# A change to a kernel

A Trainium2 kernel in raw Bass. Each change is traced through the code before it is run; then its result is given, and at the end why.

## The inputs

From the reference program:

~~~python
D_MODEL = 1024
BATCH = 1
SEQ = 2048
DEPTH = 1
DEC_BATCH = 8
DEC_SEQ = 8
PAST_LEN = 4096
PAGE_SIZE = 128
HEAD_DIM = 64
N_HEADS = D_MODEL // HEAD_DIM
SWA_HEADS = N_HEADS // 2
GDN_HEADS = N_HEADS - SWA_HEADS
SWA_KV_HEADS = 2
GQA_GROUP = SWA_HEADS // SWA_KV_HEADS
WINDOW = 128
ATTN_SCALE = HEAD_DIM ** -0.5
GDN_DK = HEAD_DIM
GDN_DV = HEAD_DIM
CONV_W = 4
GDN_CHUNK = 64
N_GROUPS = 8
EXPERTS_PER_GROUP = 8
N_EXPERTS = N_GROUPS * EXPERTS_PER_GROUP
TOP_K_IN_GROUP = 2
D_EXPERT = D_MODEL // 4
MOE_BLOCK = 128
EPS = 1e-6
SWA_Q = SWA_HEADS * HEAD_DIM
SWA_KV = SWA_KV_HEADS * HEAD_DIM
GDN_QK = GDN_HEADS * GDN_DK
GDN_V = GDN_HEADS * GDN_DV
GDN_CONV_CH = 2 * GDN_QK + GDN_V
D_MIX = SWA_Q + GDN_V
IN_SPLITS = (SWA_Q,
             SWA_Q + SWA_KV,
             SWA_Q + 2 * SWA_KV,
             SWA_Q + 2 * SWA_KV + GDN_CONV_CH,
             SWA_Q + 2 * SWA_KV + GDN_CONV_CH + GDN_V,
             SWA_Q + 2 * SWA_KV + GDN_CONV_CH + GDN_V + GDN_HEADS)
~~~

The reference program's inputs, by name, type and shape:

~~~text
x_prompt: float32 [1, 2048, 1024]
x_sample: float32 [8, 8, 1024]
cache_swa_k: float32 [1, 8, 128, 2, 64]
cache_swa_v: float32 [1, 8, 128, 2, 64]
state_gdn_conv: float32 [1, 8, 3, 1536]
state_gdn: float32 [1, 8, 8, 64, 64]
norm_mix: float32 [1, 1024]
w_in: float32 [1, 1024, 2832]
swa_sinks: float32 [1, 8]
gdn_conv_w: float32 [1, 4, 1536]
gdn_A_log: float32 [1, 8]
gdn_dt_bias: float32 [1, 8]
gdn_norm_w: float32 [1, 64]
w_out: float32 [1, 1024, 1024]
norm_ffn: float32 [1, 1024]
w_router_group: float32 [1, 1024, 8]
b_router_group: float32 [1, 8]
w_router_expert: float32 [1, 1024, 64]
b_router_expert: float32 [1, 8, 8]
w_exp_gate: float32 [1, 64, 1024, 256]
w_exp_up: float32 [1, 64, 1024, 256]
w_exp_down: float32 [1, 64, 256, 1024]
norm_final: float32 [1024]
~~~

## The kernel

This version passes the check below. Parts that the changes do not touch are left out, as marked.

~~~python
import math
from contextlib import ExitStack
import numpy as np
import concourse.bass as bass
from concourse import mybir
F32 = mybir.dt.float32
I32 = mybir.dt.int32
U32 = mybir.dt.uint32
ALU = mybir.AluOpType
ACT = mybir.ActivationFunctionType
AX = mybir.AxisListType.X
P = 128
D = 1024
SEQ = 2048
NT = SEQ // P
ABSENT = 1 << 20
DB, DT = 8, 8
# ... lines 18 to 20 left out
H = 8
HD = 64
KVH = 2
W = 128
CW = 4
CC = 3 * H * HD
QKV = H * HD + 2 * KVH * HD
ZAB = H * HD + 2 * H
DIN = QKV + CC + ZAB
KC = D // P
NG, EPG = 8, 8
NE = NG * EPG
NR = NG + NE
DE = D // 4
# ... lines 35 to 40 left out
PLACES = TILES
# ... lines 42 to 46 left out
def constants():
# ... lines 48 to 71 left out
    row = np.arange(P)
    seq = 2 * np.arange(DB // 2)[None, :] + row[:, None] // HD
    key, tok = np.arange(W + NS), row % DT
    at = key[None, None, :] - W
# ... lines 76 to 85 left out
    room = PLACES * P * np.arange(NE)
# ... lines 87 to 99 left out
ROUTE_MIX = ROUTE["live"].stop
# ... lines 101 to 103 left out
        self.eng, self.sem, self.base, self.n = eng, sem, 0, 0
# ... lines 105 to 114 left out
    def sb(self, name, shape, dt=F32):
        return self.enter_context(self.nc.sbuf_tensor(self.prefix + name, shape, dt))
# ... lines 117 to 145 left out
def rows(ap, i, n=P):
    return ap[bass.ds(i * P, n), :]
class Count:
    def __init__(self, sem, n=1, short=None):
        self.sem, self.n = sem, n
        self.short = n if short is None else short
    def after(self, eng, t, k=None):
        if t >= 0:
            here = self.short if t == SAMPLES else self.n
            lost = self.n - self.short if t > SAMPLES else 0
            eng.wait_ge(self.sem, self.n * t - lost + (here if k is None else min(k, here)))
def project_in(nc, A, S, room_out):
# ... lines 158 to 177 stand in the diff
        return NJ * s + sum(1 for i in range(min(n, NJ)) if job_at(s, i)[0])
    xs = A["x_sample"].rearrange("b t d -> (b t) d")
    xp = A["x_prompt"][0]
    w_in = A["w_in"][0].rearrange("(c p) n -> p c n", p=P)
    with Phase(nc, "p1_") as ctx:
        sb, sem = ctx.sb, ctx.sem
        on = Once(ctx)
        two = range(2)
        def count(name, n=1):
            return Count(sem(name), n)
# ... lines 188 to 190 left out
        heads, rscale = sb("heads", [P, 2, 32]), sb("rscale", [P, 1])
# ... lines 192 to 204 left out
        s_ext = room_x[:, 3 * D - 12 * DB * (DT + CW - 1):].rearrange("p (c b t) -> p c b t", c=12, b=DB)
# ... lines 206 to 209 left out
        ss, ms, rstd = ([sb(f"{n}{b}", [P, 1]) for b in two] for n in ("ss", "ms", "rstd"))
        xt = [sb("xt0", [P, KC, SN]), room_out[:, KC * H * HD:].rearrange("p (c n) -> p c n", c=KC)]
# ... lines 212 to 219 stand in the diff
        win = [sb(f"win{b}", [P, SN]) for b in two]
        zst, vst = [sb(f"zst{b}", [P, H * HD]) for b in two], [sb(f"vst{b}", [P, KVH * HD]) for b in two]
        us = sb("us", [P, 3, H * HD])
        kvst = [us[:, b, :] for b in range(3)]
        last_k = win[1]
        kp, last3 = sb("kp", [P, KVH * HD]), sb("last3", [(CW - 1) * CC // P, P])
# ... lines 226 to 236 stand in the diff
        turned, xt_vec, xt_act = count("turned", 2), count("xt_vec"), count("xt_act")
        acc_done = count("acc_done")
        freed_act, freed_vec = count("freed_act"), count("freed_vec")
        tail_kept = count("tail_kept")
# ... lines 241 to 252 stand in the diff
                  (WV, WAB, "qkv", WC)]
        MOVES = sum(max(lo, 512 * g) < min(hi, 512 * (g + 1)) for g in range(6) for lo, hi, _, _ in PIECES)
# ... lines 255 to 257 left out
        def columns(lo, hi):
            if WZ <= lo and hi <= WV:
                return w_gate[:, :, lo - WZ:hi - WZ]
            assert hi <= WZ or lo >= WV
            return w[:, :, lo:hi] if hi <= WZ else w[:, :, lo - H * HD:hi - H * HD]
        def freed(eng, n):
            if n >= 0:
                before = sum(ON_ACT[i] for i in range(n + 1))
                if ON_ACT[n]:
                    eng.wait_ge(freed_act.sem, before)
# ... lines 268 to 274 stand in the diff
                if t >= 4:
                    turned.after(sp, t - 4 if t < 6 else t - 2)
                sp.dma_start(x_at(t)[0:n_rows(t)], rows(xp, t) if t < NT else xs).then_inc(
# ... lines 278 to 285 left out
            at, wd = LOADS[0]
            sp.dma_start(columns(at, at + wd), w_in[:, :, SOURCE[at]:SOURCE[at] + wd]).then_inc(w_loaded[at], 16)
            sp.dma_start(taps_in, A["gdn_conv_w"][0].rearrange("k (c p) -> (k c) p", p=P)).then_inc(on["w_conv_in"], 16)
            sp.dma_start(rscale[:], A["c_rscale"]).then_inc(on["later_in"], 16)
            sp.dma_start(heads[:].rearrange("p u h -> p (u h)"), A["c_heads"]).then_inc(on["later_in"], 16)
            sp.dma_start(y[:, 0:2, :].rearrange("p c (b j) -> p (c b) j", b=4), A["cache_swa_k"][0].rearrange("b j h d -> j b (h d)")
# ... lines 292 to 302 stand in the diff
            sp.dma_start(conv_s[:, 0:CW - 1, :], A["state_gdn_conv"][0]).then_inc(on["misc_out"], 16)
            sp.wait_ge(on["cache_turned"], 2)
            sp.dma_start(S["kct"], y[:, 2:4, :].rearrange("p c n -> p (c n)")).then_inc(on["cache_out"], 16)
            sp.wait_ge(on["zeroed"], 1)
            for n in two:
                sp.dma_start(S["ak"][n][:, 0:W], zero[:]).then_inc(on["misc_out"], 16)
            sp.dma_start(S["av"][0:W, :], zero[:]).then_inc(on["misc_out"], 16)
            ids = S["ids"].rearrange("r c -> (r c)").rearrange("(p n) -> p n", p=P)
            for n in range(9):
                sp.dma_start(ids[:, 121 * n:121 * (n + 1)], zero[:, 0:121]).then_inc(on["misc_out"], 16)
# ... lines 313 to 328 left out
            def store_mixed():
# ... lines 330 to 337 left out
                for u in two:
                    sp.dma_start(S["kv"][SEQ:NTOK, 512 * u:512 * (u + 1)], s_kv[u * NS:(u + 1) * NS]).then_inc(on["s_out"], 16)
            def root_chain(s, step):
                if step == 0:
                    sums_kept.after(sp, s)
                    for g in range(4):
                        sp.dma_start(S["sums"][s, g], sums[32 * g:32 * g + 4]).then_inc(on["sums_out"], 16)
                elif step == 1:
                    sp.wait_ge(on["sums_out"], 64 * (s + 1))
                    sp.dma_start(roots[:], S["sums"][s].rearrange("g h (b n) -> (g h b) n", b=8)
                                 ).then_inc(on["roots_in"], 16)
                elif step == 2:
# ... lines 350 to 368 stand in the diff
                    if s == ST - 1 and n == 1:
# ... lines 370 to 391 stand in the diff
                        freed(sp, index(s, n))
                        if m < 4:
                            sp.dma_start(S["aq"][:, m, cols], win[b][:]).then_inc(win_out[b], 16)
                        else:
                            at = slice(W + s * SN, W + (s + 1) * SN)
# ... lines 397 to 399 left out
                    if kind == "gate":
                        t = 4 * s + k
                        freed(sp, index(s, n))
                        sp.dma_start(rows(S["z"], t), zst[t % 2][:]).then_inc(z_out[t % 2], 16)
                    if kind == "values":
# ... lines 405 to 425 stand in the diff
            sp.wait_ge(on["cache_out"], 16)
            sp.wait_ge(on["s_out"], 16 * 6)
            sp.wait_ge(kq_out, 16 * 8 * ST)
            for b in two:
                sp.wait_ge(win_out[b], 16 * sum(3 if m == 4 else 1 for s in range(ST) for m in range(5)
                                                if win_users(s, m) % 2 == b))
                sp.wait_ge(z_out[b], 16 * (NT - len(LATER)) // 2)
                sp.wait_ge(v_out[b], 16 * NT // 2)
            for b in range(3):
                sp.wait_ge(kv_out[b], 16 * len(range(b, 8 * ST, 3)))
# ... lines 436 to 473 left out
        def _(act):
# ... lines 475 to 488 left out
            def fill(s, i, c, job):
# ... lines 490 to 495 left out
                nc.scalar.copy(ext[q % 3][:, 0:CW - 1], tails[:, c, :]).then_inc(on["tail_taken"], 1)
                acc_done.after(act, job)
                nc.scalar.copy(ext[q % 3][:, CW - 1:], ps[:, job % 4, :]).then_inc(freed_act.sem, 1)
                act.wait_ge(on["tail_taken"], q + 1)
                freed(act, job)
                nc.scalar.copy(tails[:, c, :], ext[q % 3][:, SN:]).then_inc(tail_kept.sem, 1)
            def tanh(q, c):
                summed_taps.after(act, q)
                silu_done.after(act, q - 2)
                nc.scalar.activation(th[q % 2][:], y[:, c, :], ACT.Tanh, scale=0.5).then_inc(tanh_done.sem, 1)
# ... lines 506 to 512 stand in the diff
                act.wait_ge(v_out[b], 16 * (t // 2))
                nc.scalar.copy(vst[b][:], ps[:, job % 4, 0:KVH * HD])
                nc.scalar.copy(ab[:, t, :], ps[:, job % 4, KVH * HD:KVH * HD + 2 * H]).then_inc(freed_act.sem, 1)
            def back(s, k):
                at = 8 * s + k
                back_turned.after(act, at)
                act.wait_ge(kv_out[at % 3], 16 * (at // 3))
                if s == ST - 1:
                    act.wait_ge(on["us_out"], 16 * MOVES)
                    act.wait_ge(on["ab_in"], 16)
                nc.scalar.mul(kvst[at % 3], ps[:, BACK_BANK[k % 3], :], 0.5).then_inc(back_act.sem, 1)
            def turned_sample(step):
                act.wait_ge(on["s_turns"], step + 1)
                eight = ps[:, 7, :].rearrange("p (c b t) -> p c b t", b=DB, t=DT)
                if step == 0:
# ... lines 528 to 531 left out
                    nc.scalar.copy(s_ak, ps[:, 7, 7 * NS:]).then_inc(on["s_turned"], 1)
# ... lines 533 to 546 left out
            def sample_sums():
                act.wait_ge(on["s_sums"], 1)
                nc.scalar.copy(s_root, ps[0:NS, 7, 0:2 * H]).then_inc(on["s_sums_kept"], 1)
            def sample_back():
                act.wait_ge(on["s_backs"], 1)
                nc.scalar.copy(s_kv[0:NS], ps[0:NS, 7, :]).then_inc(on["s_back_kept"], 1)
# ... lines 553 to 557 left out
            for s in range(ST):
                for n in range(NJ + 1):
                    job = index(s, n)
                    kind, k = job_at(s, n)
                    before, kb = JOBS[n - 1] if n else ("", 0)
                    if n in SQUARE_AT and 4 * s + 4 + SQUARE_AT[n] < TILES:
                        square(4 * s + 4 + SQUARE_AT[n])
                    if n in TURN_AT and 4 * s + 4 + TURN_AT[n] < TILES:
                        evacuate_x(4 * s + 4 + TURN_AT[n])
                    if s == ST - 1 and n in TURNED_AT:
# ... lines 568 to 575 stand in the diff
                        sample_back()
                    if s == ST - 1 and n in SAMPLE_AT and SAMPLE_AT[n] < 2:
                        g = SAMPLE_AT[n]
                        act.wait_ge(on["sampled"], g + 1)
                        for b in range(3):
                            act.wait_ge(kv_out[b], 16 * len(range(b, 8 * s, 3)))
                        if g == 0:
# ... lines 583 to 585 left out
                            nc.scalar.copy(us[NS:P, 0, :], ps[NS:P, 7, :]).then_inc(on["us_ready"], 1)
                        else:
                            nc.scalar.copy(us[:, 1, :], ps[:, 7, :]).then_inc(on["us_ready"], 1)
                    if kind == "conv":
                        fill(s, n, k, job)
                    if s == 0 and n == 1:
                        act.wait_ge(on["cache_turns"], 2)
                        nc.scalar.copy(y[:, 3, :], ps[:, 7, :]).then_inc(on["cache_turned"], 1)
                    if before == "conv":
# ... lines 595 to 616 stand in the diff
            def norm(t):
                b, r = t % 2, n_rows(t)
# ... lines 619 to 625 left out
            def convolve(s, i, c, job):
# ... lines 627 to 634 left out
                for k in range(1, CW):
                    taps_own.after(dve, q, k)
                    ins = stt(y[:, c, :], src[:, k:k + SN], w_conv[:, c, k:k + 1], y[:, c, :], ALU.mult, ALU.add)
                    ins.then_inc(summed_taps.sem if k == CW - 1 else taps_own.sem, 1)
            def silu(q, c):
                tanh_done.after(dve, q)
                stt(y[:, c, :], th[q % 2][:], 1.0, y[:, c, :], ALU.add, ALU.mult).then_inc(silu_done.sem, 1)
            def window(s, m, job):
                b = win_users(s, m) % 2
# ... lines 644 to 658 stand in the diff
                back_turned.after(dve, at)
                dve.wait_ge(kv_out[at % 3], 16 * (at // 3))
                nc.vector.tensor_copy(kvst[at % 3], ps[:, BACK_BANK[k % 3], :]).then_inc(back_vec.sem, 1)
# ... lines 662 to 668 stand in the diff
                nc.vector.tensor_scalar_mul(xg[:, :, H:], ab[:, :, H:], -1.0).then_inc(on["xg_ready"], 1)
                dve.wait_ge(on["xg_ready"], 2)
                stt(eg, xg, -1.0, xg, ALU.mult, ALU.max).then_inc(on["abs_ready"], 1)
            def gate_rates():
                dve.wait_ge(on["log_ready"], 1)
                stt(eg, xg, 0.0, eg, ALU.max, ALU.add).then_inc(on["soft_ready"], 1)
                dve.wait_ge(on["soft_ready"], 1)
                dve.wait_ge(on["rate_ready"], 1)
                stt(gb[:, :, 0:H], eg[:, :, 0:H], -1.0, bc(log_rate[:], [P, TILES, H], 1), ALU.mult, ALU.mult
                    ).then_inc(on["gb_ready"], 1)
                nc.vector.tensor_scalar_mul(gb[:, :, 2 * H:], eg[:, :, H:], -1.0).then_inc(on["gb_ready"], 1)
# ... lines 680 to 697 left out
            def sample_wide():
                dve.wait_ge(on["s_rooted"], 1)
                for u in (1, 0):
                    nc.vector.tensor_copy(s_wide[u], bc(s_root[:, u * H:(u + 1) * H], [NS, H, HD], 2)).then_inc(on["s_widened"], 1)
            def sample_scale():
                for u in (1, 0):
                    dve.wait_ge(on["s_spread"], 2 - u)
                    four = s_y[:, 4 * u:4 * u + 4, :].rearrange("p c t -> p (c t)")
                    nc.vector.tensor_tensor(four, four, ps[:, 7, 256 * u:256 * u + 256], ALU.mult).then_inc(on["s_scaled"], 1)
            dve.wait_ge(on["consts_in"], 48)
            norm(0)
            for t in range(4):
# ... lines 710 to 716 left out
            for s in range(ST):
                for n in range(NJ + 1):
                    job = index(s, n)
                    kind, k = job_at(s, n)
                    before, kb = JOBS[n - 1] if n else ("", 0)
                    if n in NORM_AT and 4 * s + 4 + NORM_AT[n] < TILES:
                        norm(4 * s + 4 + NORM_AT[n])
                    if n in TURN_AT and 4 * s + 4 + TURN_AT[n] < TILES:
# ... lines 725 to 735 stand in the diff
                        for b in range(3):
                            dve.wait_ge(kv_out[b], 16 * len(range(b, 8 * s, 3)))
                        nc.vector.tensor_copy(us[0:NS, 2, :], ps[0:NS, 7, :]).then_inc(on["us_ready"], 1)
                        wd = DIN - 5 * 512
                        nc.vector.tensor_copy(us[NS:P, 2, 0:wd], ps[NS:P, 7, 0:wd]).then_inc(on["us_ready"], 1)
                    if s == 0 and n == 4:
                        dve.wait_ge(on["cache_out"], 16)
                    if kind == "conv":
                        convolve(s, n, k, job)
                    if s == 0 and n == 1:
                        dve.wait_ge(on["cache_turns"], 1)
# ... lines 747 to 770 stand in the diff
            def turn(t):
                r = n_rows(t)
                normed.after(pe, t)
                if t >= 8 and t % 4 == 0:
                    back_vec.after(pe, t - 5)
# ... lines 776 to 781 left out
            def channels(s, at, job, first):
                if first:
                    pe.wait_ge(w_loaded[max(a for a, wd in LOADS if a <= at)], 16)
# ... lines 785 to 789 left out
            def tokens(s, j, at, wd, job, first):
                if first:
                    pe.wait_ge(w_loaded[at], 32 if at == WV else 16)
                freed(pe, job - 4)
                for c in range(KC):
                    ins = mm(ps[:, job % 4, 0:wd], xt[s % 2][:, c, j * P:(j + 1) * P], columns(at, at + wd)[:, c],
                             start=(c == 0), stop=(c == KC - 1))
                ins.then_inc(acc_done.sem, 1)
            def add_squares(s, u):
                sq_done.after(pe, 8 * s + 7 - 4 * u)
# ... lines 800 to 806 stand in the diff
                if k < 4:
                    silu_done.after(pe, 12 * s + 11)
                else:
                    scaled.after(pe, 2 * s)
                if k == 0:
                    back_vec.after(pe, 4 * s - 1)
                elif k < 3:
                    (xt_vec if k == 1 else xt_act).after(pe, min(4 * s + 7, TILES - 1))
                elif k < 7:
                    back_act.after(pe, 4 * s + k - 3)
                else:
                    back_vec.after(pe, 4 * s + k - 7)
                if s == ST - 1:
                    pe.wait_ge(on["s_back_kept"], 2)
                j = k % 4
                for c in range(4):
                    ins = tr(ps[:, BACK_BANK[k % 3], c * P:(c + 1) * P], y[:, (8 if k < 4 else 4) + c, j * P:(j + 1) * P], ident[:])
                ins.then_inc(back_turned.sem, 1)
# ... lines 825 to 886 left out
            tr(ps[:, 6, 0:CW * CC // P], taps_in, ident[0:CW * CC // P, 0:CW * CC // P]).then_inc(on["taps_turned"], 1)
            for s in range(ST):
                xt_vec.after(pe, 4 * s + 3)
                xt_act.after(pe, 4 * s + 3)
                for n in range(NJ + 1):
                    job = index(s, n)
                    if n in TURN_AT and 4 * s + 4 + TURN_AT[n] < TILES:
                        turn(4 * s + 4 + TURN_AT[n])
                    if n in SUMS_AT:
                        add_squares(s, SUMS_AT[n])
                    if s == ST - 1 and n in SAMPLE_AT:
                        sample(SAMPLE_AT[n])
                    if s == ST - 1 and n in TURNED_AT:
# ... lines 900 to 913 stand in the diff
                        tr(ps[0:(CW - 1) * CC // P, 6, P:2 * P], tails[:].rearrange("p c t -> p (c t)"), ident[:]
                           ).then_inc(on["kp_turned"], 1)
# ... lines 916 to 924 left out
                    kind, k = job_at(s, n)
                    if kind:
# ... lines 927 to 930 left out
                        else:
                            at, wd = (WZ, H * HD) if kind == "gate" else (WV, KVH * HD + 2 * H)
                            tokens(s, k, at, wd, job, s == 0)
class Signal:
    def __init__(self, sem, n, ahead=1):
        self.sem, self.n, self.ahead = sem, n, ahead
    def back(self, i, d):
        return self.n * (i + (1 + self.ahead - d))
# ... lines 939 to 957 left out
        self.sums, self.tops = sums[:, 0:n], cut(tops, 0, (n, NG + 1))
# ... lines 959 to 964 left out
        self.both = cut(both, 0, (n + 1, NE))
        self.bias, self.route = bias, route
# ... lines 967 to 1030 left out
    both = c.both.rearrange("p t e -> p (t e)")
    mm(out[:, 0:(n + 1) * NE], upto[:], both, start=True, stop=False)
    for d in range(1, n + 1):
        ins = mm(out[:, d * NE:(n + 1) * NE], ones[:], both[:, 0:(n + 1 - d) * NE], start=False, stop=(d == n))
    return ins
def mix_prompt(nc, A, S, O, K):
    GH, KV = H * HD, KVH * HD
    NL = len(STEPS)
    NQ, SI = NT + 1, SAMPLES
    with Phase(nc, "p3_") as ctx:
        sb, sem = ctx.sb, ctx.sem
        on = Once(ctx)
        two = range(2)
        def count(name, n=1, short=None):
            return Count(sem(name), n, short)
# ... lines 1046 to 1053 left out
        upto, after, ones = (sb(n, [P, P]) for n in ("upto", "after", "ones"))
# ... lines 1055 to 1063 left out
        kv = [sb(f"kv{b}", [P, 2, H, HD]) for b in two]
# ... lines 1065 to 1068 left out
        th = sb("th", [P, H, HD])
# ... lines 1070 to 1105 left out
        bias, route = keys_flat[:, 6 * NE:6 * NE + NR], keys_flat[:, 6 * NE + NR:6 * NE + NR + ROUTE_MIX]
# ... lines 1107 to 1118 left out
        ps = ctx.psum([P, 8, 512], "ps")
# ... lines 1120 to 1167 left out
        for name, cache, at in (("k", A["cache_swa_k"], GH), ("v", A["cache_swa_v"], GH + KV)):
# ... lines 1169 to 1397 left out
        def _(act):
            def four(bank):
                return ps[:, bank, :].rearrange("p (h t) -> p h t", h=4)
            def pair_decays(t):
                if t == SI:
# ... lines 1403 to 1405 left out
                    src, bias = ps[:, 2:4, :].rearrange("p a (h t) -> p (a h) t", h=4), gates[:, NT, 2 * H:]
                else:
                    limited.after(act, t)
                    src, bias = dec, g_bias[:, data(t), :]
# ... lines 1410 to 1572 left out
            for t in range(NQ):
                front, back, far = t + 1 < NQ, t > 0, t > 1
# ... lines 1575 to 1610 left out
        def _(dve):
# ... lines 1612 to 1666 left out
            def sample_terms():
                b = SI % 2
                scale = bc(es[0:NS, 0:H], [NS, H, HD], 2)
# ... lines 1670 to 1687 left out
            def state_terms(t):
# ... lines 1689 to 1692 left out
                scale = bc(e_up[:, data(t), :].rearrange("p (m a) -> p a m", a=2), [P, 2, 4, HD], 3)
# ... lines 1694 to 1787 left out
            def window_output(t):
                pv_done.after(dve, t)
                proj_done.after(dve, t - 2)
                if t == SI:
                    heads = ps[:, 7, 0:4 * NS].rearrange("p (b j a t) -> p a j b t", b=DB, j=2, a=2)
# ... lines 1793 to 1847 left out
            sums = ps[:, 6, 0:NT * H].rearrange("p (t h) -> p t h", t=NT)
# ... lines 1849 to 1864 left out
            for g in two:
                heads = slice(4 * g, 4 * g + 4)
# ... lines 1867 to 1869 left out
            for t in range(NQ):
                front, back, far = t + 1 < NQ, t > 0, t > 1
# ... lines 1872 to 1953 left out
        def _(pe):
            mm, tr = nc.tensor.matmul, nc.tensor.transpose
            def pair_sums(t):
# ... lines 1957 to 1966 left out
                for k in range(4):
                    for n in two:
                        row = n * HD + 4 * data(t) + k
# ... lines 1970 to 2100 left out
            def scores(t, g):
# ... lines 2102 to 2109 left out
                if t == SI:
                    flat = aq[b][:].rearrange("p m t -> p (m t)")
                    for d in range(4 * g, 4 * g + 4):
                        for v in two:
                            row, at = 64 * (d % 2) + 32 * v, d // 2 % 2 * (W + NS)
# ... lines 2115 to 2262 left out
            for t in range(NQ):
                front, back, far = t + 1 < NQ, t > 0, t > 1
# ... lines 2265 to 2353 left out
def moe(nc, A, S, O, K):
# ... lines 2355 to 2359 left out
    wg, wu, wd = A["w_exp_gate"][0], A["w_exp_up"][0], A["w_exp_down"][0]
    yp = O["y_prompt"][0]
    ys = O["y_sample"].rearrange("b t d -> (b t) d")
    with Phase(nc, "p5_") as ctx:
        sb, sem = ctx.sb, ctx.sem
        on = Once(ctx)
# ... lines 2366 to 2371 left out
        two = range(2)
# ... lines 2373 to 2390 left out
        th = [cut(y_arena, b * DE, (DE,)) for b in two]
# ... lines 2392 to 2403 left out
        bias = work[:, 8 * D:8 * D + NR]
# ... lines 2405 to 2434 left out
        ps = ctx.psum([P, 8, 512])
        gate_in, up_in, down_in = ([sem(f"{n}{b}_in") for b in ring] for n in ("gate", "up", "down"))
# ... lines 2437 to 2528 left out
        def _(pool):
# ... lines 2530 to 2542 left out
            def gather_listed(j, b, arrived):
# ... lines 2544 to 2547 left out
                def step(k):
# ... lines 2549 to 2604 left out
            def step(i, b):
# ... lines 2606 to 2631 left out
        def _(act):
            act.wait_ge(on["shifted"], 1)
            nc.scalar.activation(last.ex, last.ex, ACT.Exp).then_inc(on["exps"], 1)
            def gate(j, b):
                act.wait_ge(gu_done.sem, gu_done.all(j))
                act.wait_ge(mid_ready.sem, mid_ready.back(j, 2))
                nc.scalar.activation(th[b], ps[:, 2 + b, 0:DE], ACT.Tanh, scale=0.5).then_inc(th_ready.sem, 1)
# ... lines 2639 to 2683 left out
        def _(dve):
# ... lines 2685 to 2736 left out
            step, k = 1, 0
            while step < NE:
                own(nc.vector.tensor_copy(cum[1 - k][:, 0:step], cum[k][:, 0:step]))
                own(tt(cum[1 - k][:, step:], cum[k][:, step:], cum[k][:, 0:NE - step], ALU.add))
                step, k = 2 * step, 1 - k
# ... lines 2742 to 2758 left out
            def gate(j, b):
                dve.wait_ge(th_ready.sem, th_ready.all(j))
                dve.wait_ge(midt_ready.sem, midt_ready.back(j, 2))
                nc.vector.scalar_tensor_tensor(mid[b], th[b], 1.0, ps[:, 2 + b, 0:DE], ALU.add, ALU.mult
                                               ).then_inc(mid_own.sem, 1)
                dve.wait_ge(mid_own.sem, mid_own.all(j))
                nc.vector.scalar_tensor_tensor(mid[b], mid[b], 0.5, ps[:, 2 + b, DE:], ALU.mult, ALU.mult
                                               ).then_inc(mid_ready.sem, 1)
# ... lines 2767 to 2805 left out
            def scale(t):
                c, o, r = t % len(kept), t % OB, n_rows(t)
                dve.wait_ge(on["rs_ready"], t + 1)
                nc.vector.scalar_tensor_tensor(out[o][0:r], out[o][0:r], rs[c][0:r], gain[0:r], ALU.mult, ALU.mult
                                               ).then_inc(on["out_ready"], 1)
# ... lines 2811 to 2904 left out
def build(nc, A, O):
    S = scratch(nc)
    with Phase(nc, "k_") as keep:
        room = keep.sb("room", [P, KC * D])
        project_in(nc, A, S, room)
        K = {"room": room, "ident": keep.sb("ident", [P, P])}
# ... lines 2911 to 2925 left out
def kernel(**inputs):
# ... lines 2927 to 2934 left out
    for name, a in named.items():
        arrays[f"in_{name}"] = a
        A[name] = nc.dram_tensor(f"in_{name}", a.shape, mybir.dt.from_np(a.dtype), kind="ExternalInput").ap()
# ... lines 2938 to 2942 left out
~~~

## The check

Each version is built for the chip and then run in the instruction-level simulator with its race detector on. The run must end, and the outputs must be finite and agree with the reference within bounds. A version can fail by a data race, a semaphore race, a deadlock, NaN or inf, wrong values, a read of memory that it has not written, or a refusal by the build. The simulator fills memory that was never written with NaN and refuses most reads of bytes that still belong to an earlier tile.

## Change 1, to the kernel above

~~~diff
--- before.py
+++ after.py
@@ -158,20 +158,27 @@
     WK, WC, WZ, WV = H * HD, H * HD + KVH * HD, H * HD + KVH * HD + CC, 2 * H * HD + KVH * HD + CC
     WAB = WV + KVH * HD
     ST, SN = 4, SEQ // 4
-    JOBS = [("conv", c) for c in (4, 5, 6, 7, 0, 1, 2, 3, 8, 9, 10, 11)] + [("window", m) for m in range(5)]
-    JOBS += [("values", 0), ("gate", 0), ("values", 1), ("values", 2), ("gate", 1), ("values", 3), ("gate", 2), ("gate", 3)]
+    WINDOWS = (4, 0, 1, 2, 3)
+    JOBS = [("conv", c) for c in (4, 5, 6, 7, 0, 1, 2, 3, 8, 9, 10, 11)] + [("values", k) for k in range(4)]
+    JOBS += [("window", m) for m in WINDOWS] + [("gate", k) for k in range(4)]
     NJ = len(JOBS)
     TURN_AT, SQUARE_AT, NORM_AT = {2: 0, 4: 1, 6: 2, 8: 3}, {0: 0, 2: 1, 4: 2, 6: 3}, {1: 0, 3: 1, 5: 2, 7: 3}
     SQUARES = {2: (0,), 3: (1,), 4: (2,), 5: (3,), 8: (4, 5), 9: (6, 7)}
-    SUMS_AT, KEEP_AT, KEYS_AT, QUERIES_AT, BACK_AT = {7: 1, 11: 0}, 12, 18, 20, 17
-    ROOTS = {13: 0, 14: 1, 15: 2, 16: 3, 19: 4}
+    SUMS_AT, KEEP_AT, SCALE_AT = {7: 1, 11: 0}, 11, 17
+    STORE_AT = {18: (0, 1), 19: (2, 3)}
+    ROOTS = {11: (0,), 12: (1,), 16: (2, 3)}
+    BACKS = {17 + k: (k,) for k in range(8)}
+    LAST_BACKS = {17 + k: (2 * k, 2 * k + 1) for k in range(4)}
     SAMPLE_AT, LAST_AT = {3: 0, 4: 1, 5: 2}, 18
-    TURNED_AT, CONV_AT, SAMPLE_SUMS_AT, WIDE_AT, SAMPLE_BACK_AT = {6: 0, 7: 1, 8: 2}, 9, 13, 14, 17
-    LAST_VALUES = JOBS.index(("values", 3))
+    TURNED_AT, CONV_AT, SAMPLE_SUMS_AT, WIDE_AT, SAMPLE_BACK_AT = {6: 0, 7: 1, 8: 2}, 9, 11, 12, 16
+    SPREAD_AT, SAMPLE_SCALE_AT, MIXED_AT = 15, 14, 17
+    LAST_VALUES, FIRST_WINDOW = JOBS.index(("values", 3)), JOBS.index(("window", WINDOWS[0]))
     BACK_BANK = [7, 4, 5]
     LATER = [("gate", k) for k in range(4)]
     def job_at(s, n):
         return JOBS[n] if n < NJ and not (s == ST - 1 and JOBS[n] in LATER) else ("", 0)
+    def backs_at(s, n):
+        return (LAST_BACKS if s == ST - 1 else BACKS).get(n, ())
     ORDER = [job_at(s, n)[0] for s in range(ST) for n in range(NJ) if job_at(s, n)[0]]
     ON_ACT = [k in ("conv", "values") for k in ORDER]
     def index(s, n):
@@ -212,8 +219,9 @@
         ext = [sb(f"ext{b}", [P, CW - 1 + SN]) for b in range(3)]
         tails = sb("tails", [P, CC // P, CW - 1])
         y = sb("y", [P, CC // P, SN])
-        th = [sb(f"th{b}", [P, SN]) for b in two]
-        yy = [sb(f"yy{b}", [P, SN]) for b in range(4)]
+        room = sb("th", [P, 2 * SN])
+        th = [room[:, b * SN:(b + 1) * SN] for b in two]
+        yy = sb("yy", [P, 4, SN])
         sums = sb("sums", [P, SN])
         roots = sb("roots", [P, SN // 8])
         spread = sb("spread", [P, 4, SN])
@@ -226,11 +234,10 @@
         ab = sb("ab", [P, TILES, 2 * H])
         log_rate, shift = sb("log_rate", [P, H]), sb("shift", [P, H])
         TH = TILES * H
-        room = spread[:].rearrange("p a n -> p (a n)")
         xg, eg, gb = (room[:, at:at + k * TH].rearrange("p (t h) -> p t h", t=TILES)
                       for at, k in ((0, 2), (2 * TH, 2), (4 * TH, 3)))
         zero = sb("zero", [P, P])
-        taps_in = th[0][0:CW * CC // P, 0:P]
+        taps_in = room[0:CW * CC // P, 0:P]
         ps = ctx.psum([P, 8, 512])
         x_in = [sem(f"x{b}_in") for b in two]
         squared, rooted, normed = count("squared"), count("rooted"), count("normed")
@@ -241,12 +248,12 @@
         summed_taps, tanh_done, silu_done, sq_done = (count(n) for n in ("summed_taps", "tanh_done", "silu_done", "sq_done"))
         taps_own = count("taps_own", 3)
         sums_done, sums_kept, scaled = count("sums_done"), count("sums_kept"), count("scaled", 4)
-        spread_in = count("spread_in", 32)
+        keys_spread, queries_spread = count("keys_spread", 32), count("queries_spread", 32)
         back_turned, back_act, back_vec = count("back_turned"), count("back_act"), count("back_vec")
         win_out, z_out, v_out = ([sem(f"{n}{b}_out") for b in two] for n in ("win", "z", "v"))
         kv_out = [sem(f"kv{b}_out") for b in range(3)]
         kq_out = sem("kq_out")
-        LOADS = [(WC + 512, 512), (WC, 512), (WC + 1024, 512), (0, 640), (WZ, 512), (WV, 144)]
+        LOADS = [(WC + 512, 512), (WC, 512), (WC + 1024, 512), (WV, 144), (0, 640), (WZ, 512)]
         SOURCE = {0: 0, WC: QKV, WC + 512: QKV + 512, WC + 1024: QKV + 1024, WZ: QKV + CC}
         w_loaded = {at: sem(f"w{at}_in") for at, _ in LOADS}
         PIECES = [(0, H * HD, "qkv", 0), (WK, WC, "qkv", WK), (WC, WZ, "conv", 0), (WZ, WV, "z", 0),
@@ -268,7 +275,7 @@
                 else:
                     eng.wait_ge(freed_vec.sem, n + 1 - before)
         def win_users(s, m):
-            return 5 * s + m
+            return 5 * s + WINDOWS.index(m)
         @block.sync
         def _(sp):
             def load_x(t):
@@ -292,11 +299,13 @@
                          ).then_inc(on["cache_in"], 16)
             load_x(4)
             load_x(5)
-            for at, wd in LOADS[1:5]:
-                sp.dma_start(columns(at, at + wd), w_in[:, :, SOURCE[at]:SOURCE[at] + wd]).then_inc(w_loaded[at], 16)
-            sp.dma_start(columns(WV, WAB), w_in[:, :, QKV - KVH * HD:QKV]).then_inc(w_loaded[WV], 16)
-            with nc.allow_non_contiguous_dma(reason="16 gate columns of each row"):
-                sp.dma_start(columns(WAB, DIN), w_in[:, :, DIN - 2 * H:]).then_inc(w_loaded[WV], 16)
+            for at, wd in LOADS[1:]:
+                if at == WV:
+                    sp.dma_start(columns(WV, WAB), w_in[:, :, QKV - KVH * HD:QKV]).then_inc(w_loaded[WV], 16)
+                    with nc.allow_non_contiguous_dma(reason="16 gate columns of each row"):
+                        sp.dma_start(columns(WAB, DIN), w_in[:, :, DIN - 2 * H:]).then_inc(w_loaded[WV], 16)
+                else:
+                    sp.dma_start(columns(at, at + wd), w_in[:, :, SOURCE[at]:SOURCE[at] + wd]).then_inc(w_loaded[at], 16)
             sp.dma_start(log_rate[:], A["gdn_A_log"].to_broadcast([P, H])).then_inc(on["gates_in"], 16)
             sp.dma_start(shift[:], A["gdn_dt_bias"].to_broadcast([P, H])).then_inc(on["gates_in"], 16)
             conv_s = S["conv_s"].rearrange("(b t) n -> b t n", b=DB)
@@ -350,19 +359,17 @@
                     sp.wait_ge(on["root_own"], 3 * s + 3)
                     sp.dma_start(S["roots"][s].rearrange("g h (b n) -> (g h b) n", b=8), roots[:]
                                  ).then_inc(on["roots_out"], 16)
-                elif step == 3:
+                else:
                     sp.wait_ge(on["roots_out"], 16 * (s + 1))
                     scaled.after(sp, 2 * s - 1)
-                    spread_roots(s, 1)
-                else:
-                    scaled.after(sp, 2 * s)
-                    spread_roots(s, 0)
-            def spread_roots(s, u):
+                    spread_roots(s, 1, spread, keys_spread)
+                    spread_roots(s, 0, yy, queries_spread)
+            def spread_roots(s, u, to, landed):
                 for a in two:
                     h = 2 * u + a
-                    sp.dma_start(spread[a * HD:(a + 1) * HD],
+                    sp.dma_start(to[a * HD:(a + 1) * HD],
                                  S["roots"][s, :, h:h + 1, :].rearrange("g o n -> o g n").to_broadcast([HD, 4, SN])
-                                 ).then_inc(spread_in.sem, 16)
+                                 ).then_inc(landed.sem, 16)
             for s in range(ST):
                 cols = slice(s * SN, (s + 1) * SN)
                 for n in range(NJ + 1):
@@ -370,22 +377,34 @@
                         load_rows()
                     if s == ST - 1 and n == 10:
                         store_samples()
-                    if s == ST - 1 and n == BACK_AT + 5:
+                    if s == ST - 1 and n == MIXED_AT:
                         store_mixed()
                     if n in TURN_AT:
                         t = 4 * (s + 1) + TURN_AT[n] + 2
                         if t < TILES:
                             load_x(t)
-                    if n in ROOTS:
-                        root_chain(s, ROOTS[n])
-                    if KEYS_AT < n <= KEYS_AT + 4:
-                        c = n - KEYS_AT - 1
+                    for step in ROOTS.get(n, ()):
+                        root_chain(s, step)
+                    for c in STORE_AT.get(n, ()):
                         scaled.after(sp, 2 * s, c + 1)
                         sp.dma_start(S["kq"][:, c, 0, cols], y[:, 4 + c, :]).then_inc(kq_out, 16)
-                    if QUERIES_AT < n <= QUERIES_AT + 4:
-                        c = n - QUERIES_AT - 1
+                    for c in STORE_AT.get(n, ()):
                         scaled.after(sp, 2 * s + 1, c + 1)
                         sp.dma_start(S["kq"][:, c, 1, cols], y[:, c, :]).then_inc(kq_out, 16)
+                    if s == ST - 1 and n == LAST_AT + 1:
+                        sp.wait_ge(on["gb_ready"], 3)
+                        sp.dma_start(S["gb"].rearrange("(n p) c -> p n c", p=P), gb).then_inc(on["gb_out"], 16)
+                        sp.wait_ge(on["kp_ready"], 1)
+                        sp.dma_start(S["kp"], kp[:]).then_inc(on["misc_out"], 16)
+                        sp.dma_start(S["last3"], last3[:]).then_inc(on["misc_out"], 16)
+                    for k in backs_at(s, n):
+                        at, tile = 8 * s + k, 4 * s + k % 4
+                        col = slice(H * HD, 2 * H * HD) if k < 4 else slice(0, H * HD)
+                        if k < 4:
+                            back_act.after(sp, 4 * s + k)
+                        else:
+                            back_vec.after(sp, 4 * s + k - 4)
+                        sp.dma_start(rows(S["kv"], tile)[:, col], kvst[at % 3]).then_inc(kv_out[at % 3], 16)
                     kind, k = job_at(s, n)
                     if kind == "window":
                         m, b = k, win_users(s, k) % 2
@@ -405,21 +424,6 @@
                         t = 4 * s + k
                         freed(sp, index(s, n))
                         sp.dma_start(S["av"][W + t * P:W + (t + 1) * P, :], vst[t % 2][:]).then_inc(v_out[t % 2], 16)
-                    if s == ST - 1 and n == LAST_VALUES + 2:
-                        sp.wait_ge(on["gb_ready"], 3)
-                        sp.dma_start(S["gb"].rearrange("(n p) c -> p n c", p=P), gb).then_inc(on["gb_out"], 16)
-                    if n > BACK_AT:
-                        k = n - BACK_AT - 1
-                        at, tile = 8 * s + k, 4 * s + k % 4
-                        col = slice(H * HD, 2 * H * HD) if k < 4 else slice(0, H * HD)
-                        if k < 4:
-                            back_act.after(sp, 4 * s + k)
-                        else:
-                            back_vec.after(sp, 4 * s + k - 4)
-                        sp.dma_start(rows(S["kv"], tile)[:, col], kvst[at % 3]).then_inc(kv_out[at % 3], 16)
-            sp.wait_ge(on["kp_ready"], 1)
-            sp.dma_start(S["kp"], kp[:]).then_inc(on["misc_out"], 16)
-            sp.dma_start(S["last3"], last3[:]).then_inc(on["misc_out"], 16)
             sp.wait_ge(on["gb_out"], 16)
             sp.wait_ge(on["us_out"], 16 * MOVES)
             sp.wait_ge(on["misc_out"], 16 * 15)
@@ -506,7 +510,8 @@
             def square_y(s, i, c):
                 silu_done.after(act, 12 * s + i)
                 sums_done.after(act, 2 * s + i // 4 - 1)
-                nc.scalar.activation(yy[i % 4][:], y[:, c, :], ACT.Square).then_inc(sq_done.sem, 1)
+                scaled.after(act, 2 * s - 1)
+                nc.scalar.activation(yy[:, i % 4, :], y[:, c, :], ACT.Square).then_inc(sq_done.sem, 1)
             def values(t, job):
                 b = t % 2
                 acc_done.after(act, job)
@@ -568,8 +573,11 @@
                         turned_sample(TURNED_AT[n])
                     if s == ST - 1 and n == CONV_AT + 1:
                         sample_tanh()
-                    if s == ST - 1 and n == CONV_AT + 3:
                         sample_squares()
+                    if n == KEEP_AT:
+                        sums_done.after(act, 2 * s + 1)
+                        act.wait_ge(on["sums_out"], 64 * s)
+                        nc.scalar.copy(sums[:], ps[:, 6, :]).then_inc(sums_kept.sem, 1)
                     if s == ST - 1 and n == SAMPLE_SUMS_AT:
                         sample_sums()
                     if s == ST - 1 and n == SAMPLE_BACK_AT:
@@ -595,22 +603,21 @@
                         tanh(12 * s + n - 1, kb)
                     for i in SQUARES.get(n, ()):
                         square_y(s, i, JOBS[i][1])
-                    if n == KEEP_AT:
-                        sums_done.after(act, 2 * s + 1)
-                        act.wait_ge(on["sums_out"], 64 * s)
-                        nc.scalar.copy(sums[:], ps[:, 6, :]).then_inc(sums_kept.sem, 1)
                     if kind == "values":
                         values(4 * s + k, job)
-                    if BACK_AT < n <= BACK_AT + 4:
-                        back(s, n - BACK_AT - 1)
-            act.wait_ge(on["gates_in"], 32)
-            nc.scalar.activation(log_rate[:], log_rate[:], ACT.Exp).then_inc(on["rate_ready"], 1)
-            act.wait_ge(on["abs_ready"], 1)
-            nc.scalar.activation(eg, eg, ACT.Exp, scale=-1.0).then_inc(on["exps_ready"], 1)
-            act.wait_ge(on["exps_ready"], 1)
-            nc.scalar.activation(eg, eg, ACT.Ln, bias=1.0).then_inc(on["log_ready"], 1)
-            act.wait_ge(on["soft_ready"], 1)
-            nc.scalar.activation(gb[:, :, H:2 * H], eg[:, :, H:], ACT.Exp, scale=-1.0).then_inc(on["gb_ready"], 1)
+                    for b in backs_at(s, n):
+                        if b < 4:
+                            back(s, b)
+                    if s == ST - 1 and n == FIRST_WINDOW + 1:
+                        act.wait_ge(on["gates_in"], 32)
+                        nc.scalar.activation(log_rate[:], log_rate[:], ACT.Exp).then_inc(on["rate_ready"], 1)
+                        act.wait_ge(on["abs_ready"], 1)
+                        nc.scalar.activation(eg, eg, ACT.Exp, scale=-1.0).then_inc(on["exps_ready"], 1)
+                        act.wait_ge(on["exps_ready"], 1)
+                        nc.scalar.activation(eg, eg, ACT.Ln, bias=1.0).then_inc(on["log_ready"], 1)
+                    if s == ST - 1 and n == FIRST_WINDOW + 2:
+                        act.wait_ge(on["soft_ready"], 1)
+                        nc.scalar.activation(gb[:, :, H:2 * H], eg[:, :, H:], ACT.Exp, scale=-1.0).then_inc(on["gb_ready"], 1)
         @block.vector
         def _(dve):
             stt = nc.vector.scalar_tensor_tensor
@@ -644,15 +651,17 @@
                 acc_done.after(dve, job)
                 before = [(r, k) for r in range(ST) for k in range(5) if win_users(r, k) < win_users(s, m)]
                 dve.wait_ge(win_out[b], 16 * sum(3 if k == 4 else 1 for r, k in before if win_users(r, k) % 2 == b))
+                if win_users(s, m) == win_users(ST - 1, 4) + 2:
+                    dve.wait_ge(on["kp_turned"], 1)
                 nc.vector.tensor_copy(win[b][:], ps[:, job % 4, :]).then_inc(freed_vec.sem, 1)
             def gate(t, job):
                 acc_done.after(dve, job)
                 dve.wait_ge(z_out[t % 2], 16 * (t // 2))
                 nc.vector.tensor_copy(zst[t % 2][:], ps[:, job % 4, :]).then_inc(freed_vec.sem, 1)
             def scale(s, u):
-                spread_in.after(dve, 2 * s + 1 - u)
+                (keys_spread if u else queries_spread).after(dve, s)
                 for c in range(4):
-                    nc.vector.tensor_tensor(y[:, 4 * u + c, :], y[:, 4 * u + c, :], spread[:, c, :], ALU.mult
+                    nc.vector.tensor_tensor(y[:, 4 * u + c, :], y[:, 4 * u + c, :], (spread if u else yy)[:, c, :], ALU.mult
                                             ).then_inc(scaled.sem, 1)
             def back(s, k):
                 at = 8 * s + k
@@ -662,7 +671,7 @@
             def gate_terms():
                 dve.wait_ge(on["gates_in"], 32)
                 freed(dve, index(ST - 1, LAST_VALUES))
-                scaled.after(dve, 2 * ST - 1)
+                silu_done.after(dve, 12 * ST - 1)
                 dve.wait_ge(on["ab_in"], 16)
                 nc.vector.tensor_tensor(xg[:, :, 0:H], ab[:, :, 0:H], bc(shift[:], [P, TILES, H], 1), ALU.add
                                         ).then_inc(on["xg_ready"], 1)
@@ -725,11 +734,11 @@
                         evacuate_x(4 * s + 4 + TURN_AT[n])
                     if s == ST - 1 and n == CONV_AT:
                         sample_conv()
-                    if s == ST - 1 and n == CONV_AT + 2:
+                    if s == ST - 1 and n == CONV_AT + 1:
                         sample_silu()
                     if s == ST - 1 and n == WIDE_AT:
                         sample_wide()
-                    if s == ST - 1 and n == WIDE_AT + 2:
+                    if s == ST - 1 and n == SAMPLE_SCALE_AT:
                         sample_scale()
                     if s == ST - 1 and SAMPLE_AT.get(n) == 2:
                         dve.wait_ge(on["sampled"], 3)
@@ -747,24 +756,24 @@
                         nc.vector.tensor_copy(y[:, 2, :], ps[:, 6, :]).then_inc(on["cache_turned"], 1)
                     if before == "conv":
                         silu(12 * s + n - 1, kb)
-                    if kind == "window":
-                        window(s, k, job)
-                    if s == ST - 1 and n == LAST_VALUES + 1:
-                        gate_terms()
-                    if s == ST - 1 and n == LAST_VALUES + 2:
-                        gate_rates()
-                    if kind == "gate":
-                        gate(4 * s + k, job)
-                    if n == KEYS_AT:
-                        scale(s, 1)
-                    if n == QUERIES_AT:
-                        scale(s, 0)
                     if s == ST - 1 and n == LAST_AT:
                         dve.wait_ge(on["kp_turned"], 1)
                         nc.vector.tensor_copy(kp[:], ps[:, 6, 0:P])
                         nc.vector.tensor_copy(last3[:], ps[0:(CW - 1) * CC // P, 6, P:2 * P]).then_inc(on["kp_ready"], 1)
-                    if n > BACK_AT + 4:
-                        back(s, n - BACK_AT - 1)
+                    for b in backs_at(s, n):
+                        if b >= 4:
+                            back(s, b)
+                    if kind == "window":
+                        window(s, k, job)
+                    if s == ST - 1 and n == FIRST_WINDOW:
+                        gate_terms()
+                    if s == ST - 1 and n == FIRST_WINDOW + 1:
+                        gate_rates()
+                    if kind == "gate":
+                        gate(4 * s + k, job)
+                    if n == SCALE_AT:
+                        scale(s, 1)
+                        scale(s, 0)
         @block.tensor
         def _(pe):
             mm, tr = nc.tensor.matmul, nc.tensor.transpose
@@ -800,7 +809,7 @@
                 if u:
                     sums_kept.after(pe, s - 1)
                 for g in range(4):
-                    ins = mm(ps[32 * g:32 * g + 32, 6, :], heads[:, u, :], yy[g][:], start=(u == 1), stop=(u == 0))
+                    ins = mm(ps[32 * g:32 * g + 32, 6, :], heads[:, u, :], yy[:, g, :], start=(u == 1), stop=(u == 0))
                 ins.then_inc(sums_done.sem, 1)
             def back(s, k):
                 at = 8 * s + k
@@ -900,14 +909,14 @@
                         turn_sample(TURNED_AT[n])
                     if s == ST - 1 and n == SAMPLE_SUMS_AT:
                         sample_sums()
-                    if s == ST - 1 and n == WIDE_AT + 1:
+                    if s == ST - 1 and n == SPREAD_AT:
                         spread_sample_roots()
                     if s == ST - 1 and n == SAMPLE_BACK_AT:
                         turn_sample_back()
-                    if n > BACK_AT:
-                        back(s, n - BACK_AT - 1)
+                    for b in backs_at(s, n):
+                        back(s, b)
                     if s == ST - 1 and n == LAST_AT:
-                        freed(pe, index(s, 16))
+                        freed(pe, index(s, FIRST_WINDOW))
                         tail_kept.after(pe, 12 * ST - 1)
                         sums_kept.after(pe, s)
                         tr(ps[:, 6, 0:P], last_k[:, SN - P:SN], ident[:])
~~~

### Trace

1. Hunks in order.
- Constants: the jobs become conv n=0–11, values 12–15, window (4,0,1,2,3) 16–20, gate 21–24; new step tables; `backs_at`.
- `th` becomes two halves of a 1024-column `room`; `yy` becomes one [P,4,SN] tensor.
- `xg, eg, gb` and `taps_in` are cut from the new `room`.
- `spread_in` splits into `keys_spread` and `queries_spread`; `LOADS` reordered.
- `win_users` follows `WINDOWS`.
- SP: load order; both spreads in step 3 (`spread`, `yy`); `kq`, `gb`, `kp`, `last3`, `kv` stores and `store_mixed` moved.
- ACT: `scaled` wait in `square_y`; sample, keep (bank 6), back and gate steps moved.
- DVE: `kp_turned` wait in `window`; `scale` reads `yy`; `gate_terms` waits on `silu_done`; loop reordered.
- PE: `yy[:, g, :]`; spread at n=15; backs (banks 7, 4, 5); `freed(pe, index(s, FIRST_WINDOW))`.

2. Space and operands. `th` and `yy` keep their byte totals and one semaphore is added. `TILES` is defined in lines left out; `t < NT else xs` points to 17, so TH=136 and `gb` ends at 7·136=952, inside 1024 columns. `taps_in` covers the bytes it had as `th[0][0:48, 0:P]`. The DMA target `yy[a*HD:(a+1)*HD]` takes its partitions from dim 0 and is SBUF; `yy[:, g, :]` is a 512-column SBUF moving operand.

3. Can the root DMA into `yy` overtake the squares? ACT writes `yy` and increments `sq_done`; `add_squares(s, 0)` waits for 8s+8 and its last matmul increments `sums_done`. The Trainium skill, "TensorE: Matmul & The Clock Gate", states that matmuls complete in program order, so that increment covers all four reads. ACT's copy waits `sums_done.after(act, 2 * s + 1)` and increments `sums_kept`, and SP passes `sums_kept.after(sp, s)` at n=11, ahead of the DMA at n=16. The chain is complete.

4. Can the next squares overwrite the roots in `yy`? `scaled.after(act, 2 * s - 1)` is skipped at s=0, waits 8 at s=1 and 24 at s=3, which is all eight products of group s−1. The same 8s on SP guards `spread` and keeps each spread semaphore to one pair of DMAs in flight; `scale` waits 32(s+1), the full pair. The Trainium skill, "DMA: Bandwidth & Descriptors", warns that only the full count means the data landed, and these waits are full counts.

5. Gate terms in `th`. The dropped wait `scaled.after(dve, 2 * ST - 1)` guarded `spread`, which no longer holds them. `silu_done.after(dve, 12 * ST - 1)` waits 48, the last printed read of `th`, and each silu waited for its tanh. `ab` rows 12–15 are covered by `freed(dve, index(3, 15))`, an ACT job, the sample row by `ab_in`. The target of `sample_tanh` is in lines left out.

6. Window buffers. At s=3, m=4 has user 15, so b=1, which is `last_k = win[1]`. PE reads it at n=18 after `freed(pe, index(s, 16))`, the DVE copy of m=4. The next writer of `win[1]` is m=1, user 17=15+2, at n=18, behind `dve.wait_ge(on["kp_turned"], 1)` and behind `win_out[1]`, whose sum includes the three DMAs of m=4. At s=0 users are 0–4: m=1 (n=18, b=0) waits 48 from SP n=16, m=2 (n=19, b=1) waits 16 from SP n=17. The final `win_out` waits use the same `win_users`.

7. Sample chain at s=3, tested for a cycle. ACT n=10 runs `sample_tanh` then `sample_squares`; DVE reaches `sample_silu` at the top of n=10 after `silu(44)`, which needs only ACT n=9. ACT n=11 waits on PE's `add_squares` and `sample_sums` at n=11; PE gets there after job 10, which needs the fill of n=6. DVE n=14 waits on `s_spread`, issued by PE at n=15. PE's jobs at n=12–14 need the fills of n=8–10 on ACT, and `sample_wide` is at DVE n=12, so nothing printed on that path needs DVE beyond n=13. ACT n=16 `sample_back` follows PE n=16. The inner waits of the PE sample functions and the producer of `s_rooted` are left out.

8. Root chain. SP n=11 waits `sums_kept`, n=12 waits `sums_out` 64(s+1), n=16 waits `root_own` 3s+3 and `roots_out`. Between them SP stores values after ACT's n=12–15; ACT's value at n=14 waits `v_out[0]` for the store of SP n=12, which depends on nothing later. DVE's `scale` at n=17 then needs only SP n=16's first DMAs, issued before the window store.

9. Backs for s<3, k at n=17+k. PE k=0 (bank 7) waits `back_vec` 4s; k=1, 2 wait the `xt` evacuations; k=3 waits `back_act` 4s+1; k=4 waits `scaled` 8s+4 from DVE n=17. Evacuation of at=8s+k waits for the store of at−3, issued three steps earlier on SP. SP n=18 waits `scaled` up to 8s+6 and n=19 up to 8s+8, both from DVE n=17. `kq_out` still gets 8 DMAs a group; the wait inside `convolve` is left out.

10. Backs for s=3, two a step.
- n=17: PE k=0, 1 after `s_back_kept` 2; ACT evacuates, then waits `abs_ready` (DVE n=16) and increments `log_ready`; DVE copies m=0, runs `gate_rates`, scales.
- n=18: PE k=3 reuses bank 7 after `back_act` 13; ACT at=27 waits `kv_out[0]` 144, the store of at=24 at SP n=17; ACT then waits `soft_ready` from DVE n=17.
- n=19: k=4 (bank 4) after `back_act` 14, k=5 (bank 5) after 15; DVE at=28 and 29 wait 144 for at=25 (SP n=17) and at=26 (SP n=18).
- n=20: k=6 (bank 7) after `back_act` 16, k=7 (bank 4) after `back_vec` 13; at=31 waits `kv_out[1]` 160 for at=28 at SP n=19. SP first needs `gb_ready` 3 (DVE n=17 and ACT n=18) and `kp_ready` (DVE n=18).
Every wait points to an earlier step or to an earlier position in the same step.

11. Bank 6 and totals. PE's `kp` transposes wait `sums_kept.after(pe, s)`; DVE reads after `kp_turned`. The moved `gb`, `kp` and `last3` stores carry their waits with them, so `misc_out` and `gb_out` receive the same increments. `w_loaded[WV]` still receives 32, waited in `tokens`; the `first` argument for `channels` is left out.

12. Weighing. The printed lines give no unordered access, no wait met by mixed increments and no cycle. The riskiest new access is the root DMA into `yy`, closed by `sums_kept.after(sp, s)` before it and `scaled.after(act, 2 * s - 1)` after it; next is DVE's wait at n=14 on PE's n=15, which step 7 finds free of a cycle. The residual risk lies in the unprinted sample and root code. The version is expected to pass.

Verdict before the run: it passes the check (chance of passing: 77 in 100).

### Result

The version failed with a data race.

~~~text
PsumBankConflict: PSUM bank conflict (core 0): DVE READ(p1_ps) and the earlier PE WRITE(p1_ps) both use PSUM bank 7, partitions 0-31, and nothing orders them: the earlier instruction is PE instruction #1096 and engine DVE is only synchronized with PE instructions through #1092.
Prior Instruction I-3691 :  PE Matmult out=[dt.float32@p1_ps_set+3776:[[4096, 128], [1, 64]]] in=[dt.float32@p1_ident_set:[[128, 64], [1, 64]], dt.float32@p1_x_set+2432:[[3072, 64], [1, 128]]] start_tensor_calc=True stop_tensor_calc=True tile_size=(64, 128) tile_position=(0, 0)  update:S[p1_s_spread]++1
Current Instruction I-2287 : DVE TensorTensor wait:S[p1_s_spread]>=1 out=[dt.float32@p1_x_set+256:[[3072, 128], [1, 256]]] in=[dt.float32@p1_x_set+256:[[3072, 128], [1, 256]], dt.float32@p1_ps_set+3840:[[4096, 128], [1, 256]]] op=AluOpType.mult  update:S[p1_s_scaled]++1
~~~

## Trying a fix

DVE's product reads `ps` from 3840 = 7·512+256, the u=1 half of bank 7, after `s_spread` >= 1. PE #1096 writes 3776 = 7·512+192, 64 columns of the u=0 half; the wait covers PE only through #1092. Disjoint columns still share bank 7, partitions 0-31. Previously `sample_scale` ran at n=16, after DVE's window job at n=15 had waited `acc_done` for a matmul PE issued after the whole spread. The change made n=12-15 values, evacuated by ACT, and set `SAMPLE_SCALE_AT` to 14, so that accidental order is gone. `2 - u` orders just one half. A repair can order both spread halves before the first read; waiting for 2 in `sample_scale` does that and keeps the new schedule. No other printed wait shows this slip.

~~~diff
--- before.py
+++ after.py
@@ -711,5 +711,5 @@
             def sample_scale():
                 for u in (1, 0):
-                    dve.wait_ge(on["s_spread"], 2 - u)
+                    dve.wait_ge(on["s_spread"], 2)
                     four = s_y[:, 4 * u:4 * u + 4, :].rearrange("p c t -> p (c t)")
                     nc.vector.tensor_tensor(four, four, ps[:, 7, 256 * u:256 * u + 256], ALU.mult).then_inc(on["s_scaled"], 1)
~~~

The old last pass already waited for 2, so that count is reached, and #1096 itself carries an increment. Both reads of bank 7 now follow both spread halves. PE issues the halves in one function at n=15, likely needing only `sample_wide` at DVE n=12, so no cycle is expected. No space or count changes. The main risk is a second fault in the moved sample, gate or back steps, whose inner waits are partly left out. Chance of passing: 76 in 100.

The patched version passed the check.

The pass confirms that counting both increments before the first read orders the conflicting pair; the patched version was not run on a chip. It is a cure and keeps `SAMPLE_SCALE_AT` at 14. It gives up only an overlap inside one bank that was never safe. The forecast's "No space or count changes" is inexact: the first trip's wait rises from 1 to 2. Its "likely needing only `sample_wide`" guesses at left-out lines.

## Why change 1 failed

The Trainium skill, "PSUM — Partial Sum Buffer", states that two engines at once in one bank and quadrant collide even on disjoint columns, so each write there must be ordered before the read or after it. Before the change `acc_done`, waited for in `window` on DVE, gave that order, since matmuls complete in order. By the same page a chip raises `PSUM_COLLISION` and may read wrong data if the accesses overlap in time.

The trace in hindsight. Step 7 visited the place: "DVE n=14 waits on `s_spread`, issued by PE at n=15." It tested that wait for a cycle only and not for which PE writes its count covers; step 12 ranked it second and closed it as "free of a cycle". The printed `sample_scale` shows the count `2 - u`, which is 1 on the first trip, and two reads of halves of one bank, `ps[:, 7, 256 * u:256 * u + 256]`. A read released at the first of two increments should have raised the question of what PE still writes. Listing DVE's waits before that read, old against new, would have shown the lost `acc_done.after(dve, job)` of the window at n=15. Step 12's claim of "no unordered access" is therefore false. Step 4's "24 at s=3, which is all eight products of group s−1" recounts correctly, as do the counts of step 10. Step 9's "issued three steps earlier on SP" holds only for k≥3; for k<3 the store of at−3 belongs to the previous group, or at s=0 does not exist, which has no bearing on the failure.

To carry over. When a PSUM access is moved, check that every access by another engine to that bank and quadrant, not only to the same columns, is still ordered before or after it, by its own wait or by another, and which earlier wait on the same engine used to give that order.
